# A change to a kernel

A Trainium2 kernel in raw Bass. Each change is traced through the code before it is run; then its result is given, and at the end why.

## The inputs

From the reference program:

~~~python
D_MODEL = 1024
BATCH = 1
SEQ = 512
DEPTH = 1
HEAD_DIM = 128
MIX_WIDTH = D_MODEL
GDN_WIDTH = MIX_WIDTH // 2
RET_WIDTH = MIX_WIDTH - GDN_WIDTH
GDN_HEADS = GDN_WIDTH // HEAD_DIM
RET_HEADS = RET_WIDTH // HEAD_DIM
SHORT_CONV = 4
FFN_CONV = 3
D_FF = ((8 * D_MODEL // 3 + 255) // 256) * 256
CHUNK = 64
RET_ROPE_BASE = 10000.0
EPS = 1e-6
IN_SPLITS = (GDN_WIDTH, GDN_WIDTH, GDN_WIDTH, GDN_WIDTH, GDN_HEADS, GDN_HEADS,
             RET_WIDTH, RET_WIDTH, RET_WIDTH, RET_WIDTH)
IN_COLS = 4 * GDN_WIDTH + 2 * GDN_HEADS + 4 * RET_WIDTH
DEPTH_2 = 2
HEAD_DIM_2 = 64
Q_HEADS = 8
KV_HEADS = 2
GROUP = Q_HEADS // KV_HEADS
ATTN_WIDTH = Q_HEADS * HEAD_DIM_2
KV_WIDTH = KV_HEADS * HEAD_DIM_2
WINDOW = 128
BLOCK = 128
POOL_WIDTH = D_MODEL - ATTN_WIDTH
POOL_WINDOWS = (2, 4, 8, 16)
POOL_GROUPS = len(POOL_WINDOWS)
POOL_GC = POOL_WIDTH // POOL_GROUPS
EVEN_IN = ATTN_WIDTH + 2 * KV_WIDTH + ATTN_WIDTH + POOL_WIDTH + POOL_WIDTH
CONV_WIDTH = D_MODEL
CONV_K = 31
def setup_inputs(seed=0):
    out = dict(first_inputs(seed))
    for name, value in second_inputs(seed + 1).items():
        if name != "x":
            out[name + "_2"] = value
    return out
def setup_inputs(seed=0):
    import zlib
    import numpy as np
    out = dict(_drawn_inputs(seed))
    spreads = {}
    factors = {'gdn_norm_w': 4.504, 'mlp_norm_w': 2.939, 'a_sinks_2': 3.802, 'c_ln_b_2': 4.766}
    for name, (base, spread) in spreads.items():
        noise = np.random.default_rng([zlib.crc32(name.encode()), seed]).standard_normal(out[name].shape)
        drawn = base * np.exp(spread * noise) if base else spread * noise
        out[name] = __import__('jax').numpy.asarray(drawn.astype(out[name].dtype))
    for name, factor in factors.items():
        out[name] = (out[name] * factor).astype(out[name].dtype)
    return out
~~~

## The kernel

This version passes the check below. Parts that the changes do not touch are left out, as marked.

~~~python
import math
from contextlib import ExitStack
import numpy as np
import concourse.bass as bass
from concourse import mybir
P = 128
S = 512
D = 1024
KT = D // P
NB = S // P
H = 4
GW = H * P
# ... lines 13 to 26 left out
MUL, ADD, SUB = ALU.mult, ALU.add, ALU.subtract
# ... lines 28 to 35 left out
U1, U2, U3, U4, U5, U6, U7, U8 = 0, 32, 40, 84, 108, 126, 134, 158
UNITS = 166
M1, M2, M3, M4, M5, M6, M7, M8 = 0, 32, 40, 84, 92, 110, 118, 142
# ... lines 39 to 45 stand in the diff
        n += 3 if U6 <= 2 * q < U7 else 2
    return n
def acc_round(st):
    return st - (st > 6)
def build(nc, a, const, out):
    ctx = ExitStack()
    with ctx:
        base = (nc.sbuf_base + 31) // 32 * 32
        def at(name, shape, dt, off):
            return nc.alloc_sbuf_tensor_at(name, shape, dt, offset=base + off)
        def sem(name):
            return ctx.enter_context(nc.semaphore(name))
        RAW = at("raw", [P, 2, KT, 256], F32, 0)
        WH = at("w_hi", [P, 4, 4, P], F32R, 16384)
        WL = at("w_lo", [P, 4, 4, P], F32R, 24576)
        XA = at("x_a", [P, KT, 2, S], F32R, 32768)
        AR = 65536
        G = 204800
        IDENT = at("ident", [P, P], F32, G)
        ONES = at("ones", [P, P], F32, G + 512)
        RSTD = at("rstd", [P, S], F32, G + 1024)
# ... lines 67 to 71 left out
        RCOL = at("rstd_col", [P, NB], F32, G + 7200)
        CB = at("const_bias", [P, 4], F32, G + 7232)
# ... lines 74 to 76 left out
        RV = at("ret_v", [P, H, NB, P], F32, AR + 24576)
# ... lines 78 to 114 left out
        BETA = SM[:, 3, :]
# ... lines 116 to 123 left out
        RES = at("res", [P, KT, S], F32, AR)
        XB = at("x_b", [P, KT, 2, S], F32R, AR + 16384)
# ... lines 126 to 133 left out
        A3 = AR + 49152
        QS = at("q_s", [P, 4, S], F32, A3)
        KS = at("k_s", [P, S], F32, A3 + 8192)
        VS = at("v_s", [P, NB, P], F32, A3 + 10240)
        GA = at("ga", [P, 4, S], F32, A3 + 12288)
        GB = at("gb", [P, 4, S], F32, A3 + 20480)
# ... lines 140 to 145 left out
        UPD = at("u_pad", [P, 3, S + 16], F32, A3 + 75776)
        ITAB = at("inv_cnt", [P, 4, 16], F32, A3 + 82112)
        AS = at("att_small", [P, 8, 8], F32, A3 + 82368)
        SINK = at("sink", [P, QH], F32, A3 + 82624)
        SQ3 = at("sq3", [P, 2, S], F32, A3 + 82656)
        Y = at("y", [P, KT, S], F32, A3 + 57344)
        YT = at("y_t", [P, 2, S], F32, A3 + 75776)
        GPW = S + CK - 1
        GLU = at("glu", [P, KT, GPW], F32, A3)
        CV = at("conv", [P, KT, S], F32, A3 + 17344)
        GT3 = at("gate3", [P, KT, S], F32, A3 + 57344)
# ... lines 157 to 163 stand in the diff
        w_hi, w_lo = sem("w_hi_ready"), sem("w_lo_ready")
        half_done = sem("half_done")
        bank_free = sem("bank_free")
        op_src, op_hi, op_lo = sem("op_src"), sem("op_hi"), sem("op_lo")
        sq_ready, acc_done = sem("sq_ready"), sem("acc_done")
        stat_filled, rstd_ready = sem("stat_filled"), sem("rstd_ready")
        dchain, achain, gchain = sem("dve_step"), sem("act_step"), sem("pool_step")
        x_in, c_in, out_done = sem("x_in"), sem("const_in"), sem("out_done")
# ... lines 172 to 177 left out
        abt_filled, abt_ready, rcol_ready = sem("abt_filled"), sem("abt_ready"), sem("rcol_ready")
# ... lines 179 to 207 left out
        diag_ready, glu_ready = sem("tap_diag_ready"), sem("glu_ready")
        cv_filled, cv_ready = sem("conv_part_filled"), sem("conv_ready")
# ... lines 210 to 216 stand in the diff
        def vec(name, k=0):
            c = VEC_AT[name] + k
            return VEC[:, c:c + 1]
        @block.sync
        def _(sp):
# ... lines 222 to 228 stand in the diff
                    sp.dma_start(RAW[:, slot, k0:k0 + kn, :], rows(w, r0 + k0 * P, kn, c0)) \
                        .then_inc(raw_in[slot], 16)
            for b in range(NB):
                sp.dma_start(XTOK[:, b, :], a["x"][0, b * P:(b + 1) * P, :]).then_inc(x_in, 16)
            sp.dma_start(IDENT[:, :], const["ident"]).then_inc(c_in, 16)
# ... lines 234 to 244 left out
            w_in = a["w_in"][0]
# ... lines 246 to 253 left out
            sp.dma_start(ROWS[0:124, 4, :], dc[124:248, :]).then_inc(c_in, 16)
# ... lines 255 to 257 left out
            sp.dma_start(ALD[:, 0:4], a["gdn_a_log"][0].rearrange("(a n) -> a n", a=1)
                         .broadcast_to([P, 4])).then_inc(c2_in, 16)
            sp.dma_start(ALD[:, 4:8], a["gdn_dt_bias"][0].rearrange("(a n) -> a n", a=1)
                         .broadcast_to([P, 4])).then_inc(c2_in, 16)
            sp.dma_start(MASK[:, :], const["masks"]).then_inc(c2_in, 16)
            sp.dma_start(CS[:, :, :], const["cos_sin"]).then_inc(c2_in, 16)
            sp.dma_start(DR[:, :, :], const["ret_decay"]).then_inc(c2_in, 16)
            R = 4 * GW + 8
            starts = [512, 768, 0, 256, 1024, 1280, R + 1024, R + 1280, R, R + 512, R + 256, R + 768,
# ... lines 267 to 273 stand in the diff
                c0 = (p - 16) * 256
                for k0, r0 in ((0, GW), (4, 0)):
                    sp.dma_start(RAW[:, p % 2, k0:k0 + 4, :], rows(w_out, r0, 4, c0)) \
                        .then_inc(raw_in[p % 2], 16)
                if p == 17:
                    sp.wait_ge(op_lo, 16)
                    for b in range(NB):
                        sp.dma_start(XTOK2[:, b, :], a["x"][0, b * P:(b + 1) * P, :]).then_inc(x2_in, 16)
            w_up = a["w_up"][0]
            with sp.Fori(0, 11) as i:
                for s in range(2):
                    sp.wait_ge(w_lo, i * 8 + 4 * (U3 // 2 + s - 1))
# ... lines 286 to 293 left out
            for p in range(U5 // 2, U6 // 2):
                free_slot(p)
                j = p - U5 // 2
                if j in (0, 1, 3, 4):
                    c0 = (0 if j < 2 else 768) + 128 * ((j + 1) % 2 if j > 2 else j)
# ... lines 299 to 304 left out
                if j == 0:
                    sp.wait_ge(half_done, 2 * U5)
                    sp.dma_start(ALI[:, :, :], const["alibi"]).then_inc(ali_in, 16)
                    sp.dma_start(PW[:, :, :], a["b_pool_w_2"][0].rearrange("g c d -> c g d")) \
                        .then_inc(ali_in, 16)
                    sp.dma_start(ITAB[:, :, :], const["inv_cnt"]).then_inc(ali_in, 16)
                    sp.dma_start(SINK[:, :], a["a_sinks_2"][0].rearrange("(a n) -> a n", a=1)
                                 .broadcast_to([P, QH])).then_inc(ali_in, 16)
            w6 = a["ab_w_out_2"][0]
            for p in range(U6 // 2, U7 // 2):
                free_slot(p)
                c0 = (p - U6 // 2) * 256
                for kv in range(2):
                    sp.dma_start(RAW[kv * 64:(kv + 1) * 64, p % 2, 0:4, :],
                                 w6[kv * 256:(kv + 1) * 256, c0:c0 + 256]
# ... lines 320 to 350 stand in the diff
        def ring_half(w, n):
            w = w[:, n % 4, 0:half_k(n), :]
            return w.rearrange("p k (v d) -> p k v d", v=2) if by_heads(n) else w
        @block.gpsimd
        def _(gp):
            def split_lo(n, later=0):
                gp.wait_ge(w_hi, later + n + 1)
                nc.gpsimd.tensor_tensor(ring_half(WL, n), raw_half(n), f32(ring_half(WH, n)), SUB) \
                    .then_inc(w_lo, 1)
            def unit(u):
                split_lo(2 * u)
                split_lo(2 * u + 1)
# ... lines 363 to 397 left out
            for u in range(U4, UNITS):
                unit(u)
                k = u - U7 - 2
                if 0 <= k < KT:
                    if k == 0:
                        gp.wait_ge(half_done, 2 * U7)
                        gp.wait_ge(par_ready, 4)
                    n0, n1 = sum(PE_TAPS[:k]), sum(PE_TAPS[:k + 1])
                    nc.gpsimd.tensor_tensor(DG[:, n0:n1, :],
                                            IDENT[:, :].unsqueeze(1).broadcast_to([P, n1 - n0, P]),
                                            DCW[:, CK - (n1 - n0):CK, k].unsqueeze(2)
                                            .broadcast_to([P, n1 - n0, P]), MUL).then_inc(diag_ready, 1)
        @block.scalar
        def _(act):
            steps = [0]
            def step(ins):
                steps[0] += 1
# ... lines 415 to 421 stand in the diff
                    act.wait_ge(raw_in[p % 2], 16 * loads_before(p))
                    if n >= 4:
                        act.wait_ge(half_done, n - 3)
                else:
                    act.wait_ge(raw_in[p % 2], i * 32 + 16 * loads_before(p))
# ... lines 427 to 434 stand in the diff
                if k >= 2:
                    if st == 6:
                        act.wait_ge(ln_added, k - 1)
                    else:
                        act.wait_ge(acc_done, 8 * acc_round(st) + k - 1)
                nc.scalar.activation(dst, src, ACT.Square).then_inc(sq_ready, 1)
            def stat(st):
                if st == 6:
                    act.wait_ge(ln_added, KT)
                else:
                    act.wait_ge(stat_filled, acc_round(st) + 1)
                step(nc.scalar.activation(RSTD[:, :], PS[:, 6 if st == 6 else 7, :], ACT.Ln,
                                          bias=CB[:, 0:1], scale=1.0 / D))
                nc.scalar.activation(RSTD[:, :], RSTD[:, :], ACT.Exp, scale=-0.5).then_inc(rstd_ready, 1)
# ... lines 449 to 460 left out
            def values(c):
                act.wait_ge(tok_filled, 2 * c + 2)
                for h in range(H):
                    nc.scalar.activation(VB[:, h, :], PS[:, 5, h * P:(h + 1) * P], ACT.Copy,
                                         scale=BETA[:, 4 * c + h:4 * c + h + 1]).then_inc(tokv_ready, 1)
# ... lines 466 to 487 left out
            for u in range(U1, U2):
# ... lines 489 to 545 left out
                if u == 29:
                    act.wait_ge(bank_free, M1 + 28)
# ... lines 548 to 553 left out
                if u == 31:
                    weights_t(3)
# ... lines 556 to 561 stand in the diff
            act.wait_ge(o_ready, 4)
            nc.scalar.activation(RR[:, :, :], KQ[:, :, 1, :], ACT.Square).then_inc(rsq_ready, 1)
            act.wait_ge(rssq_filled, 3)
            step(nc.scalar.activation(RR[:, :, :], MX, ACT.Ln, bias=CB[:, 0:1], scale=1.0 / P))
            nc.scalar.activation(RR[:, :, :], RR[:, :, :], ACT.Exp, scale=-0.5).then_inc(rr_ready, 1)
            act.wait_ge(bank_free, M1 + 32)
            nc.scalar.activation(GT[:, 4:8, :], GT[:, 4:8, :], ACT.Silu).then_inc(gate_done, 1)
            for h in range(H):
                act.wait_ge(op_src, 12 + h + 1)
                operand_hi(KQ[:, h, 1, :], XA[:, 4 + h, 0, :], 1.0)
            def from_residual(k):
                act.wait_ge(bank_free, M2 + k + 1)
# ... lines 574 to 586 left out
            with act.Fori(0, 11) as i:
                for j in range(4):
# ... lines 589 to 593 left out
                    else:
                        act.wait_ge(ff_prod, i * 2 + j - 1)
                        nc.scalar.activation(ACTS[:, bass.ds(i * 2 + (j - 2), 1), 0, :]
                                             .rearrange("p a s -> p (a s)"), PRODF[:, j - 2, :], ACT.Copy) \
                            .then_inc(ff_hi, 1)
            for u in range(U4, U5 + 1):
                if u > U4 and (u - U4) % 6 == 0:
                    for k in (2 * ((u - U4) // 6) - 2, 2 * ((u - U4) // 6) - 1):
                        act.wait_ge(bank_free, M4 + k + 1)
# ... lines 603 to 608 stand in the diff
                operand_hi(RES[:, k, :], XA[:, k, 0, :], vec("pre0", k))
                square(3, k, RES[:, k, :], SQ3[:, k % 2, :])
            def probs(j):
                act.wait_ge(sc_ready, j + 1)
                lo = P if j < 2 else 0
                for t in range(4):
                    nc.scalar.activation(SB[:, j % 2, t, lo:256], SB[:, j % 2, t, lo:256], ACT.Exp,
                                         bias=AS[:, 1, t:t + 1], accum_out=AS[:, 2, t:t + 1]) \
                        .then_inc(p_exp, 1)
                nc.scalar.activation(AS[:, 3, 0:4], AS[:, 3, 0:4], ACT.Exp).then_inc(p_exp, 1)
            for u in range(U5, U6):
                splits(u)
# ... lines 621 to 626 stand in the diff
                    nc.scalar.activation(PTS[:, :, lo:2, :],
                                         PS[:, 6:8, :].rearrange("p b (t w i) -> p (b t) w i", t=2, w=2)
                                         [:, :, lo:2, :], ACT.Copy).then_inc(pt_ready, 1)
                if 0 <= j < 8:
                    probs(j)
                if 1 <= j <= 8:
                    b, kv = (j - 1) // 2, (j - 1) % 2
                    act.wait_ge(ov_filled, j)
                    nc.scalar.activation(MIXF[kv * HD2:(kv + 1) * HD2, 0:4, b * P:(b + 1) * P],
                                         PS[kv * HD2:(kv + 1) * HD2, 6, :]
                                         .rearrange("p (t i) -> p t i", t=4), ACT.Copy).then_inc(ov_taken, 1)
                if j == 9:
                    act.wait_ge(py_filled, 1)
                    for g in range(4):
                        nc.scalar.activation(PL[:, g, :], MX[:, g, :], ACT.Copy,
                                             scale=vec("pool_scale", g)).then_inc(py_taken, 1)
                    act.wait_ge(bank_free, M5 + 10)
                    nc.scalar.activation(GA[:, :, :], GA[:, :, :], ACT.Silu).then_inc(gate_done, 1)
                if j == 10:
                    for t in range(4):
                        act.wait_ge(op_src, 24 + t + 1)
                        operand_hi(MIXF[:, t, :], XB[:, t, 0, :], 1.0)
                if j >= 9:
# ... lines 650 to 655 stand in the diff
                act.wait_ge(op_src, 28 + g + 1)
                operand_hi(MIXF[:, 4 + g, :], XB[:, 4 + g, 0, :], 1.0)
            for u in range(U6, U7):
                splits(u)
                k = u - U6
# ... lines 661 to 666 stand in the diff
            for k in range(KT):
                act.wait_ge(op_src, 32 + k + 1)
                operand_hi(RES[:, k, :], XA[:, k, 0, :], vec("pre1", k))
                square(5, k, RES[:, k, :], SQ3[:, k % 2, :])
            stat(5)
            for u in range(U7, U8):
                splits(u)
                j = u - U7
                if j < 16 and j % 4 >= 2:
# ... lines 676 to 681 stand in the diff
            for k in range(KT):
                act.wait_ge(cm_taken, k + 1)
                square(6, k, CV[:, k, :], CT[:, k % 2, :])
            stat(6)
            for k in range(KT + 1):
                if k < KT:
                    act.wait_ge(ln_in, k + 1)
                    nc.scalar.activation(CV[:, k, :], CV[:, k, :], ACT.Silu, bias=vec("ln_b", k)) \
                        .then_inc(ln_done, 1)
# ... lines 691 to 710 stand in the diff
            steps = [0]
            late = [None]
            def step(ins):
                steps[0] += 1
# ... lines 715 to 721 stand in the diff
                    .then_inc(op_lo, 1)
            def accumulate(st, k, sq):
                n = 8 * acc_round(st) + k
                dve.wait_ge(sq_ready, 8 * st + k + 1)
                if k == 0:
                    v.tensor_copy(ACC[:, :], sq).then_inc(acc_done, 1)
                else:
                    dve.wait_ge(acc_done, n)
                    v.tensor_tensor(ACC[:, :], ACC[:, :], sq, ADD).then_inc(acc_done, 1)
# ... lines 731 to 823 left out
            for u in range(U1, U2):
# ... lines 825 to 871 left out
                if u == 16:
# ... lines 873 to 879 left out
                    v.scalar_tensor_tensor(out=T[:, :, :], in0=T[:, :, :], scalar=-1.0,
                                           in1=IDENT[:, :].unsqueeze(1).broadcast_to([P, 16, P]),
                                           op0=MUL, op1=ADD).then_inc(t2_ready, 1)
                if 18 <= u <= 23:
                    level(u - 18)
                if u in RET_GAP:
# ... lines 886 to 902 stand in the diff
                    v.tensor_tensor(GT[:, u - 24, :], PS[:, u % 4, :], RSTD[:, :], MUL).then_inc(bank_free, 1)
                if u == 1:
# ... lines 905 to 1012 left out
            def pool(g):
                src = UPD[:, 0, :]
                for i in range(g + 1):
                    dst = UPD[:, 1 + i % 2, :]
                    sh = 1 << i
                    step(v.tensor_tensor(dst[:, 16:], src[:, 16:], src[:, 16 - sh:16 + S - sh], ADD))
                    src = dst
                step(v.scalar_tensor_tensor(out=PL[:, g, :], in0=src[:, 16:], scalar=0.5 ** (g + 1),
                                            in1=UPD[:, 0, 16:], op0=MUL, op1=SUB))
                step(v.tensor_tensor(src[:, 16:32], src[:, 16:32], ITAB[:, g, :], MUL))
                v.tensor_tensor(PL[:, g, 0:16], src[:, 16:32], UPD[:, 0, 16:32], SUB).then_inc(pool_ready, 1)
            dve.wait_ge(ali_in, 64)
# ... lines 1025 to 1048 stand in the diff
                if n == 16:
                    dve.wait_ge(ov_taken, 8)
                    dve.wait_ge(gate_done, 3)
                    for t in range(4):
                        v.tensor_tensor(MIXF[:, t, :], MIXF[:, t, :], GA[:, t, :], MUL).then_inc(op_src, 1)
                    for t in range(4):
                        operand_lo(32 + t, MIXF[:, t, :], XB[:, t, 1, :], XB[:, t, 0, :])
            dve.wait_ge(py_taken, 4)
            for g in range(5):
                if g < 4:
                    dve.wait_ge(gate_done, 4 + g)
# ... lines 1060 to 1073 stand in the diff
                        accumulate(5, q, SQ3[:, q % 2, :])
            for k in range(KT):
                tile_done(U6 + k)
                v.tensor_copy(Y[:, k, :], PS[:, (M6 + k) % 4, :]).then_inc(bank_free, 1)
# ... lines 1078 to 1084 stand in the diff
            def taps(n, tiles):
                for _ in range(n):
                    if tap_at[0] == len(todo) or todo[tap_at[0]][0] >= tiles:
# ... lines 1088 to 1101 left out
            for u in range(U7, U8):
# ... lines 1103 to 1106 left out
                bank = PS[:, (M7 + n) % 4, :]
                dst = ABUF[:, n % 4, :] if n < 16 else GT3[:, n - 16, :]
# ... lines 1109 to 1124 left out
            for k in range(KT):
                v.scalar_tensor_tensor(out=CV[:, k, :], in0=PS[:, 7, :], scalar=-1.0 / D, in1=CV[:, k, :],
                                       op0=MUL, op1=ADD).then_inc(cm_taken, 1)
            dve.wait_ge(rstd_ready, 7)
            dve.wait_ge(gate_done, 16 - 1)
            for k in range(KT + 2):
                if k < KT:
                    v.scalar_tensor_tensor(out=CV[:, k, :], in0=CV[:, k, :], scalar=vec("ln_g", k),
                                           in1=RSTD[:, :], op0=MUL, op1=MUL).then_inc(ln_in, 1)
                if 1 <= k <= KT:
                    dve.wait_ge(ln_done, k)
                    v.tensor_tensor(CV[:, k - 1, :], CV[:, k - 1, :], GT3[:, k - 1, :], MUL) \
# ... lines 1137 to 1149 stand in the diff
            def operand(f):
                pe.wait_ge(op_hi, f + 1)
                pe.wait_ge(op_lo, f + 1)
            def three(out, w_hi_, w_lo_, x_hi_, x_lo_, first, last):
                mm(out, w_hi_, x_hi_, start=first, stop=False)
                mm(out, w_hi_, x_lo_, start=False, stop=False)
                return mm(out, w_lo_, x_hi_, start=False, stop=last)
            def half_unit(n, out, X, k0, kn, first, last, fill=None, later=None):
                for s_ in (w_hi, w_lo):
                    pe.wait_ge(s_, n + 1 if later is None else later + (n + 1))
                for k in range(kn):
                    if fill is not None:
                        operand(8 * fill + k0 + k)
                    ins = three(out, WH[:, n % 4, k, :], WL[:, n % 4, k, :],
# ... lines 1164 to 1187 stand in the diff
            def rstd_columns(n):
                pe.wait_ge(rstd_ready, n)
                for b in range(NB):
                    ins = mm(PS[:, 6, b:b + 1], RSTD[0:1, b * P:(b + 1) * P], ONES[0:1, 0:1],
                             start=True, stop=True)
                return ins
# ... lines 1194 to 1304 left out
            def ret_ssq(r):
# ... lines 1306 to 1308 left out
                for h in range(2):
                    ins = mm(PS[:, 4 + h, :], ONES[:, :], RR[:, 2 * r + h, :], start=True, stop=True)
# ... lines 1311 to 1317 stand in the diff
                    stat(0)
                if u == 3:
                    pe.wait_ge(ab_split, 2)
                    pe.wait_ge(rstd_ready, 1)
                    for k in range(KT):
                        ins = three(PS[0:8, 7, :], ABH[:, k, :], ABL[:, k, :], XA[:, k, 0, :], XA[:, k, 1, :],
# ... lines 1324 to 1429 left out
            with pe.Fori(0, 2) as i:
                for j in range(12):
                    g, t, o = j // 2 % 3, j % 2, j // 6
                    m = M4 + 2 * o + t
                    if g == 0:
                        pe.wait_ge(bank_free, i * 4 + (m - 3))
                    kn = 4 if g < 2 else 3
                    for hf in range(2):
                        half_unit(2 * (U4 + j) + hf, PS[:, m % 4, :], ACTS, 8 * g + kn * hf, kn,
                                  g == 0 and hf == 0, g == 2 and hf == 1, later=i * 24)
            stat(2)
            def probs_t(j):
# ... lines 1442 to 1447 stand in the diff
                                 SB[:, j % 2, t, w * P:(w + 1) * P], IDENT[:, :])
                ins.then_inc(pt_filled, 1)
# ... lines 1450 to 1460 left out
            def values(j):
# ... lines 1462 to 1464 left out
                for w in range(0 if b else 1, 2):
                    ins = mm(PS[r, 6, :], VS[:, b - 1 + w, r], PTS[:, :, w, :],
                             start=(w == (0 if b else 1)), stop=(w == 1))
# ... lines 1468 to 1485 stand in the diff
                    scores(j)
                if 1 <= j <= 8:
# ... lines 1488 to 1510 left out
                             start=(t == 0), stop=(t == n - 1))
                ins.then_inc(cv_filled, 1)
# ... lines 1513 to 1521 stand in the diff
            for k in range(KT):
                pe.wait_ge(cv_ready, k + 1)
                ins = mm(PS[:, 7, :], ONES[:, :], CV[:, k, :], start=(k == 0), stop=(k == KT - 1))
            ins.then_inc(cm_filled, 1)
            for k in range(KT):
# ... lines 1527 to 1544 stand in the diff
    masks = [(i <= j).astype(f), (j < i).astype(f), ((i % 2 == 1) & (j == i - 1)).astype(f)]
    for level in range(6):
# ... lines 1547 to 1588 left out
~~~

## The check

Each version is built for the chip and then run in the instruction-level simulator with its race detector on. The run must end, and the outputs must be finite and agree with the reference within bounds. A version can fail by a data race, a semaphore race, a deadlock, NaN or inf, wrong values, a read of memory that it has not written, or a refusal by the build. The simulator fills memory that was never written with NaN and refuses most reads of bytes that still belong to an earlier tile.

## Change 1, to the kernel above

~~~diff
--- before.py
+++ after.py
@@ -39,7 +39,27 @@
 PAIRS = UNITS // 2
 FILL = {1: 0, 2: 1, 3: 2, 5: 3, 6: 4, 7: 5, 8: 6}
 PE_TAPS = [6, 6, 6, 6, 6, 6, 8, 8]
+REST_BANK = [4, 5, 7, 6]
 RET_GAP = [19, 20, 23, 24]
+QUADS = (U2, U5, U6, U7)
+WIDE = (12, U8, U8 + 4)
+def unit_half(n):
+    for q in QUADS:
+        if 0 <= n - 2 * q < 8:
+            return q + (n - 2 * q) % 4, (n - 2 * q) // 4
+    return n // 2, n % 2
+def halves_when_done(u):
+    for q in QUADS:
+        if 0 <= u - q < 4:
+            return 2 * q + 5 + u - q
+    for q in WIDE:
+        if 0 <= u - q < 4:
+            return 2 * q + 8
+    return 2 * u + 2
+def wide(u):
+    return any(0 <= u - q < 4 for q in WIDE)
+def split_when_free(p):
+    return 4 * p - 2 if 2 * (p - 2) in QUADS else 4 * (p - 1)
 def loads_before(p):
     n = 0
     for q in range(p % 2, p + 1, 2):
@@ -157,7 +177,9 @@
         DG = at("tap_diag", [P, sum(PE_TAPS), P], F32, AR + 16384)
         ABUF = at("a_buf", [P, 4, S], F32, A3 + 41920)
         CT = at("c_t", [P, 2, S], F32, A3 + 50112)
-        OTOK = at("out_tok", [P, NB, D], F32, A3 + 17344)
+        REST = at("x_by_token", [P, NB, D], F32, A3)
+        YTOK = at("y_by_token", [P, NB, D], F32, A3 + 57344)
+        WPOST = at("post_w", [P, D], F32, A3 + 75776)
         PS = ctx.enter_context(nc.psum_tensor("ps", [P, 8, S], F32))
         MX = PS[:, 4:8, :]
         raw_in = [sem("raw_in0"), sem("raw_in1")]
@@ -210,7 +232,10 @@
         ln_added = sem("ln_square_added")
         ln_in, ln_done = sem("ln_in"), sem("ln_silu")
         cm_filled, cm_taken = sem("mean_filled"), sem("mean_taken")
-        ot_filled, ot_ready = sem("out_t_filled"), sem("out_t_ready")
+        vt_filled, vt_ready = sem("att_v_filled"), sem("att_v_ready")
+        wpost_in, y_done, ysq_done = sem("post_w_in"), sem("y_block_done"), sem("y_squared")
+        yss_ready, ysd_ready = sem("y_sum_ready"), sem("y_deviation_ready")
+        rest_filled, rest_taken, ot_ready = sem("x_t_filled"), sem("x_t_taken"), sem("out_ready")
         block = ctx.enter_context(nc.Block())
         def f32(ap):
             return ap.bitcast(F32)
@@ -222,7 +247,12 @@
             def rows(w, r0, n, c0):
                 return w[r0:r0 + n * P, bass.ds(c0, 256)].rearrange("(k p) c -> p k c", p=P)
             def free_slot(p):
-                sp.wait_ge(w_lo, 4 * (p - 1))
+                sp.wait_ge(w_lo, split_when_free(p))
+            def wide_pair(p, w, r0, c0):
+                for k in (0, 2):
+                    sp.dma_start(RAW[:, p % 2, 2 * k:2 * k + 4, :].rearrange("p (k t) c -> p k (t c)", t=2),
+                                 w[r0 + k * P:r0 + (k + 2) * P, c0:c0 + 512]
+                                 .rearrange("(k p) c -> p k c", p=P)).then_inc(raw_in[p % 2], 16)
             def pair(p, slot, w, c0, r0=0, n=8):
                 m = n // 2
                 for k0, kn in ((0, m), (m, n - m)):
@@ -267,7 +297,10 @@
                       R + 1536, R + 1792, 1536, 1792]
             for p in range(2, 16):
                 free_slot(p)
-                pair(p, p % 2, w_in, starts[p])
+                if wide(2 * p):
+                    wide_pair(p, w_in, (p - 6) * 512, starts[6])
+                else:
+                    pair(p, p % 2, w_in, starts[p])
             w_out = a["w_out"][0]
             for p in range(16, 20):
                 free_slot(p)
@@ -320,31 +353,41 @@
                                  .rearrange("(t d) c -> d t c", d=HD2)).then_inc(raw_in[p % 2], 16)
                 sp.dma_start(RAW[:, p % 2, 4:8, :], rows(w6, 512, 4, c0)).then_inc(raw_in[p % 2], 16)
             w7 = a["c_w_in_2"][0]
-            with sp.Fori(0, 4) as i:
-                for s in range(2):
-                    sp.wait_ge(w_lo, i * 8 + 4 * (U7 // 2 + s - 1))
-                    pair(0, (U7 // 2 + s) % 2, w7, i * 256 + s * D)
+            for p in range(U7 // 2, U7 // 2 + 8):
+                free_slot(p)
+                j = p - U7 // 2
+                pair(p, p % 2, w7, (j // 2) * 256 + (j % 2) * D)
+                if j == 2:
+                    sp.wait_ge(op_src, 40)
+                    sp.dma_start(WPOST[:, :], a["post_norm_2"][1:2, :].broadcast_to([P, D])) \
+                        .then_inc(wpost_in, 16)
             for p in range(U7 // 2 + 8, U8 // 2):
                 free_slot(p)
                 pair(p, p % 2, w7, 2 * D + (p - U7 // 2 - 8) * 256)
             w8 = a["c_w_out_2"][0]
             for p in range(U8 // 2, PAIRS):
                 free_slot(p)
-                pair(p, p % 2, w8, (p - U8 // 2) * 256)
+                j = p - U8 // 2
+                wide_pair(p, w8, (j % 2) * 512, (j // 2) * 512)
             for b in range(NB):
-                sp.wait_ge(ot_ready, KT)
-                sp.dma_start(out[0, b * P:(b + 1) * P, :], OTOK[:, b, :]).then_inc(out_done, 16)
-            sp.wait_ge(out_done, 16 * NB)
+                for g in range(2):
+                    sp.wait_ge(ot_ready, 2 * b + g + 1)
+                    sp.dma_start(out[0, b * P:(b + 1) * P, g * 512:(g + 1) * 512],
+                                 YTOK[:, b, g * 512:(g + 1) * 512]).then_inc(out_done, 16)
+            sp.wait_ge(out_done, 32 * NB)
         def half_k(n):
-            u = n // 2
+            u = unit_half(n)[0]
             return 3 if U4 <= u < U5 and ((u - U4) // 2) % 3 == 2 else 4
         def by_heads(n):
-            u = n // 2
+            u = unit_half(n)[0]
             return U5 <= u < U5 + 4 or U5 + 6 <= u < U5 + 10
         def raw_half(n):
             kn = half_k(n)
-            r = RAW[:, (n // 4) % 2, kn * (n % 2):kn * (n % 2) + kn, :]
-            t = (n // 2) % 2
+            u, hf = unit_half(n)
+            if wide(u):
+                return RAW[:, (u // 2) % 2, 2 * (n % 4):2 * (n % 4) + 2, :].rearrange("p k (t c) -> p (k t) c", t=2)
+            r = RAW[:, (u // 2) % 2, kn * hf:kn * hf + kn, :]
+            t = u % 2
             if by_heads(n):
                 return r.rearrange("p k (v t d) -> p k v t d", v=2, t=2)[:, :, :, t, :]
             return r[:, :, t * P:(t + 1) * P]
@@ -415,7 +458,7 @@
                 ins.then_inc(achain, 1)
                 act.wait_ge(achain, steps[0])
             def split_hi(n, i=None):
-                p = n // 4
+                p = unit_half(n)[0] // 2
                 if n >= UNITS * 2:
                     return
                 if i is None:
@@ -427,8 +470,11 @@
                     act.wait_ge(half_done, i * 8 + n - 3)
                 nc.scalar.activation(ring_half(WH, n), raw_half(n), ACT.Copy).then_inc(w_hi, 1)
             def splits(u):
+                if u not in QUADS:
+                    split_hi(2 * u + 3)
+                split_hi(2 * u + 4)
+            def split_early(u):
                 split_hi(2 * u + 3)
-                split_hi(2 * u + 4)
             def operand_hi(src, dst, scale):
                 nc.scalar.activation(dst, src, ACT.Copy, scale=scale).then_inc(op_hi, 1)
             def square(st, k, src, dst):
@@ -556,6 +602,7 @@
                     new_values(3)
                     outputs(3)
             act.wait_ge(half_done, 2 * U2)
+            split_early(U2)
             for h in range(H):
                 act.wait_ge(op_src, 8 + h + 1)
                 operand_hi(RV[:, h, :, :].rearrange("p b i -> p (b i)"), XA[:, h, 0, :], 1.0)
@@ -603,6 +650,7 @@
                         square(2, k, RES[:, k, :], SQ4B[:, k % 2, :])
                 if u < U5:
                     splits(u)
+            split_early(U5)
             stat(2)
             for k in range(KT):
                 act.wait_ge(op_src, 16 + k + 1)
@@ -621,6 +669,10 @@
                 if u == U5:
                     stat(3)
                 j = u - (U5 + 6)
+                if j == 0:
+                    act.wait_ge(vt_filled, 1)
+                    nc.scalar.activation(VS[:, :, :], PS[:, 7, :].rearrange("p (b d) -> p b d", b=NB),
+                                         ACT.Copy).then_inc(vt_ready, 1)
                 if 1 <= j <= 8:
                     act.wait_ge(pt_filled, j)
                     lo = 1 if j - 1 < 2 else 0
@@ -650,6 +702,7 @@
                     g = j - 9
                     act.wait_ge(bank_free, M5 + 14 + g + 1)
                     nc.scalar.activation(GB[:, g, :], GB[:, g, :], ACT.Silu).then_inc(gate_done, 1)
+            split_early(U6)
             act.wait_ge(bank_free, M5 + 18)
             nc.scalar.activation(GB[:, 3, :], GB[:, 3, :], ACT.Silu).then_inc(gate_done, 1)
             for g in range(4):
@@ -661,6 +714,7 @@
                 if k >= 1:
                     act.wait_ge(bank_free, M6 + k)
                     square(4, k - 1, Y[:, k - 1, :], SQ3[:, (k - 1) % 2, :])
+            split_early(U7)
             act.wait_ge(bank_free, M6 + KT)
             square(4, KT - 1, Y[:, KT - 1, :], SQ3[:, 1, :])
             stat(4)
@@ -676,6 +730,7 @@
                     act.wait_ge(bank_free, M7 + j + 1)
                     nc.scalar.activation(ABUF[:, j % 4, :], ABUF[:, j % 4, :], ACT.Sigmoid) \
                         .then_inc(sig_done, 1)
+            split_hi(2 * U8 + 3)
             for k in range(KT):
                 act.wait_ge(bank_free, M7 + 16 + k + 1)
                 nc.scalar.activation(GT3[:, k, :], GT3[:, k, :], ACT.Silu).then_inc(gate_done, 1)
@@ -691,20 +746,34 @@
                 if k >= 1:
                     act.wait_ge(op_src, 40 + k)
                     operand_hi(CV[:, k - 1, :], XB[:, k - 1, 0, :], 1.0)
-            for u in range(U8, UNITS):
-                splits(u)
-                k = u - U8
-                if k >= 1:
-                    act.wait_ge(bank_free, M8 + k)
-                    square(7, k - 1, Y[:, k - 1, :], CT[:, (k - 1) % 2, :])
-            act.wait_ge(bank_free, M8 + KT)
-            square(7, KT - 1, Y[:, KT - 1, :], CT[:, 1, :])
-            stat(7)
-            for k in range(KT):
-                act.wait_ge(ot_filled, k + 1)
-                nc.scalar.activation(OTOK[:, :, k * P:(k + 1) * P],
-                                     PS[:, 4 + k % 4, :].rearrange("p (b f) -> p b f", b=NB), ACT.Copy) \
-                    .then_inc(ot_ready, 1)
+                if k >= 2:
+                    split_hi(2 * U8 + k + 2)
+            def x_by_token(k):
+                act.wait_ge(rest_filled, k + 1)
+                nc.scalar.activation(REST[:, :, k * P:(k + 1) * P],
+                                     PS[:, REST_BANK[k % 4], :].rearrange("p (b f) -> p b f", b=NB),
+                                     ACT.Copy).then_inc(rest_taken, 1)
+            def squares_by_token(g):
+                for b in range(NB):
+                    if b < NB - 1:
+                        act.wait_ge(y_done, 3 * g + b + 1)
+                    else:
+                        act.wait_ge(half_done, 2 * U8 + 8 * (g + 1))
+                    if 4 * g + b >= 2:
+                        act.wait_ge(ysq_done, 4 * g + b - 1)
+                    nc.scalar.activation(CT[:, b % 2, :], PS[:, (M8 + b) % 4, :], ACT.Square,
+                                         accum_out=AS[:, 0, 4 * g + b:4 * g + b + 1]).then_inc(ysq_done, 1)
+            for k in range(4):
+                x_by_token(k)
+            split_hi(2 * U8 + 11)
+            squares_by_token(0)
+            for k in range(4):
+                split_hi(2 * U8 + 12 + k)
+                x_by_token(4 + k)
+            squares_by_token(1)
+            act.wait_ge(yss_ready, 1)
+            nc.scalar.activation(AS[:, 2, 0:4], AS[:, 1, 0:4], ACT.Sqrt, bias=CB[:, 0:1], scale=1.0 / D) \
+                .then_inc(ysd_ready, 1)
         @block.vector
         def _(dve):
             v = nc.vector
@@ -715,7 +784,7 @@
                 ins.then_inc(dchain, 1)
                 dve.wait_ge(dchain, steps[0] if late[0] is None else late[0] + steps[0])
             def tile_done(u):
-                dve.wait_ge(half_done, 2 * (u + 1))
+                dve.wait_ge(half_done, halves_when_done(u))
             def operand_lo(f, src, dst_lo, dst_hi, scale=1.0):
                 dve.wait_ge(op_hi, f + 1)
                 v.scalar_tensor_tensor(out=dst_lo, in0=src, scalar=scale, in1=f32(dst_hi), op0=MUL, op1=SUB) \
@@ -886,17 +955,19 @@
                     ret_scores(RET_GAP.index(u))
                 if u in (24, 26, 28, 30):
                     keys((u - 24) // 2)
-                tile_done(u)
+                if not 12 <= u < 15:
+                    tile_done(u)
                 if u == 0:
                     dve.wait_ge(rstd_ready, 1)
                 if u < 12:
                     conv_tile(u)
-                elif u < 16:
-                    if u == 12:
-                        dve.wait_ge(rcol_ready, 1)
-                    v.tensor_tensor(RV[:, u - 12, :, :], PS[:, u % 4, :].rearrange("p (b d) -> p b d", b=NB),
-                                    RCOL[:, :].unsqueeze(2).broadcast_to([P, NB, P]), MUL) \
-                        .then_inc(bank_free, 1)
+                elif u < 15:
+                    pass
+                elif u == 15:
+                    dve.wait_ge(rcol_ready, 1)
+                    for b in range(NB):
+                        v.tensor_scalar(RV[:, :, b, :], PS[:, b, :].rearrange("p (h d) -> p h d", h=H),
+                                        RCOL[:, b:b + 1], None, MUL).then_inc(bank_free, 1)
                 elif u < 24:
                     rotate_tile(u)
                 else:
@@ -1025,24 +1096,15 @@
             for u in range(U5, U6):
                 n = u - U5
                 j = n - 6
-                if n == 1:
-                    dve.wait_ge(abt_filled, 2)
-                    v.tensor_copy(RCOL[:, :], PS[:, 6, 0:NB]).then_inc(rcol_ready, 1)
                 if 0 <= j < 8:
                     scores(j)
                 tile_done(u)
                 if n == 0:
                     dve.wait_ge(rstd_ready, 4)
                 bank = PS[:, (M5 + n) % 4, :]
-                if n == 5:
-                    dve.wait_ge(rcol_ready, 2)
-                    v.tensor_tensor(VS[:, :, :], bank.rearrange("p (b d) -> p b d", b=NB),
-                                    RCOL[:, :].unsqueeze(2).broadcast_to([P, NB, P]), MUL) \
-                        .then_inc(bank_free, 1)
-                else:
-                    dst = (QS[:, n, :] if n < 4 else KS[:, :] if n == 4 else GA[:, n - 6, :] if n < 10 else
-                           UPD[:, 0, 16:] if n < 14 else GB[:, n - 14, :])
-                    v.tensor_tensor(dst, bank, RSTD[:, :], MUL).then_inc(bank_free, 1)
+                dst = (QS[:, n, :] if n < 4 else KS[:, :] if n == 4 else SQ3[:, 0, :] if n == 5 else
+                       GA[:, n - 6, :] if n < 10 else UPD[:, 0, 16:] if n < 14 else GB[:, n - 14, :])
+                v.tensor_tensor(dst, bank, RSTD[:, :], MUL).then_inc(bank_free, 1)
                 if 10 <= n < 14:
                     dve.wait_ge(bank_free, M5 + n + 1)
                     pool(n - 10)
@@ -1060,14 +1122,14 @@
                     v.tensor_tensor(MIXF[:, 4 + g, :], PL[:, g, :], GB[:, g, :], MUL).then_inc(op_src, 1)
                 if g >= 1:
                     operand_lo(36 + g - 1, MIXF[:, 3 + g, :], XB[:, 3 + g, 1, :], XB[:, 3 + g, 0, :])
-            def post(st, name, f, yt, last):
+            def post(st, name, f, yt):
                 dve.wait_ge(rstd_ready, st + 1)
                 for k in range(KT + 1):
                     if k < KT:
                         step(v.scalar_tensor_tensor(out=yt[:, k % 2, :], in0=Y[:, k, :], scalar=vec(name, k),
                                                     in1=RSTD[:, :], op0=MUL, op1=MUL))
                         v.tensor_tensor(RES[:, k, :], RES[:, k, :], yt[:, k % 2, :], ADD).then_inc(op_src, 1)
-                    if k >= 1 and not last:
+                    if k >= 1:
                         q = k - 1
                         dve.wait_ge(op_src, 32 + k)
                         operand_lo(f + q, RES[:, q, :], XA[:, q, 1, :], XA[:, q, 0, :], vec("pre1", q))
@@ -1078,7 +1140,7 @@
                 if k >= 1:
                     accumulate(4, k - 1, SQ3[:, (k - 1) % 2, :])
             accumulate(4, KT - 1, SQ3[:, (KT - 1) % 2, :])
-            post(4, "post0", 40, YT, False)
+            post(4, "post0", 40, YT)
             step(v.memset(GLU[:, :, 0:CK - 1], 0.0))
             tap_at = [0]
             todo = [(k, i) for k in range(KT) for i in range(CK - PE_TAPS[k] + 1)]
@@ -1137,13 +1199,24 @@
                         .then_inc(op_src, 1)
                 if k >= 2:
                     operand_lo(48 + k - 2, CV[:, k - 2, :], XB[:, k - 2, 1, :], XB[:, k - 2, 0, :])
-            for k in range(KT):
-                tile_done(U8 + k)
-                v.tensor_copy(Y[:, k, :], PS[:, (M8 + k) % 4, :]).then_inc(bank_free, 1)
-                if k >= 1:
-                    accumulate(7, k - 1, CT[:, (k - 1) % 2, :])
-            accumulate(7, KT - 1, CT[:, 1, :])
-            post(7, "post1", 0, ABUF, True)
+            dve.wait_ge(wpost_in, 16)
+            for g in range(2):
+                for b in range(NB):
+                    dve.wait_ge(ysq_done, 4 * g + b + 1)
+                    v.tensor_tensor(YTOK[:, b, g * 512:(g + 1) * 512], PS[:, (M8 + b) % 4, :],
+                                    WPOST[:, g * 512:(g + 1) * 512], MUL).then_inc(bank_free, 1)
+            dve.wait_ge(ysq_done, 8)
+            v.tensor_tensor(AS[:, 1, 0:4], AS[:, 0, 0:4], AS[:, 0, 4:8], ADD).then_inc(yss_ready, 1)
+            dve.wait_ge(ysd_ready, 1)
+            step(v.reciprocal(AS[:, 3, 0:4], AS[:, 2, 0:4]))
+            dve.wait_ge(bank_free, M8 + 8)
+            dve.wait_ge(rest_taken, KT)
+            for b in range(NB):
+                for g in range(2):
+                    y = YTOK[:, b, g * 512:(g + 1) * 512]
+                    v.scalar_tensor_tensor(out=y, in0=y, scalar=AS[:, 3, b:b + 1],
+                                           in1=REST[:, b, g * 512:(g + 1) * 512],
+                                           op0=MUL, op1=ADD).then_inc(ot_ready, 1)
         @block.tensor
         def _(pe):
             mm, tr = nc.tensor.matmul, nc.tensor.transpose
@@ -1164,24 +1237,41 @@
                                 X[:, k0 + k, 0, :], X[:, k0 + k, 1, :],
                                 first and k == 0, last and k == kn - 1)
                 ins.then_inc(half_done, 1)
-            def unit(u, m, X, fill=None, later=None, mlater=None):
+            def unit(u, m, X, fill=None, later=None, mlater=None, midway=None):
+                for q in QUADS:
+                    if 0 <= u - q < 4:
+                        if u == q:
+                            for j in range(4):
+                                pe.wait_ge(bank_free, m + j - 3)
+                                half_unit(2 * q + j, PS[:, (m + j) % 4, :], X, 0, 4, True, False,
+                                          fill if j == 0 else None)
+                            if midway is not None:
+                                stat(midway)
+                        half_unit(2 * q + 4 + u - q, PS[:, m % 4, :], X, 4, 4, False, True,
+                                  fill if u == q else None)
+                        return
                 if m >= 4:
                     pe.wait_ge(bank_free, m - 3 if mlater is None else mlater + (m - 3))
                 out = PS[:, m % 4, :]
                 half_unit(2 * u, out, X, 0, 4, True, False, fill, later)
                 half_unit(2 * u + 1, out, X, 4, 4, False, True, fill, later)
-            def unit_by_token(u, m, X):
-                pe.wait_ge(bank_free, m - 3)
+            def wide_half(n, X, fill=None, last_of=None):
+                q0 = max(q for q in WIDE if q <= n // 2)
+                k = n - 2 * q0
+                m = q0 if q0 < U2 else M8 + q0 - U8
                 for s_ in (w_hi, w_lo):
-                    pe.wait_ge(s_, 2 * u + 2)
+                    pe.wait_ge(s_, n + 1)
+                if fill is not None:
+                    operand(8 * fill + k)
+                w, wl = (r[:, n % 4, :, :].rearrange("p t c -> p (t c)") for r in (WH, WL))
                 for b in range(NB):
-                    out = PS[:, m % 4, b * P:(b + 1) * P]
-                    for k in range(KT):
-                        r = (2 * u + k // 4) % 4
-                        xh, xl = (X[:, k, q, b * P:(b + 1) * P] for q in range(2))
-                        ins = three(out, xh, xl, WH[:, r, k % 4, :], WL[:, r, k % 4, :], k == 0, k == KT - 1)
-                        if b == NB - 1 and k % 4 == 3:
-                            ins.then_inc(half_done, 1)
+                    if k == 0:
+                        pe.wait_ge(bank_free, m + b - 3)
+                    xh, xl = (X[:, k, q, b * P:(b + 1) * P] for q in range(2))
+                    ins = three(PS[:, (m + b) % 4, :], xh, xl, w, wl, k == 0, k == KT - 1)
+                    if k == KT - 1 and b < NB - 1 and last_of is not None:
+                        ins.then_inc(last_of, 1)
+                ins.then_inc(half_done, 1)
             def stat(st):
                 pe.wait_ge(acc_done, 8 * (acc_round(st) + 1))
                 mm(PS[:, 7, :], ONES[:, :], ACC[:, :], start=True, stop=True).then_inc(stat_filled, 1)
@@ -1311,7 +1401,8 @@
                 ins.then_inc(rssq_filled, 1)
             for u in range(U1, U2):
                 if 12 <= u < 16:
-                    unit_by_token(u, u, XA)
+                    wide_half(2 * u, XA)
+                    wide_half(2 * u + 1, XA)
                 else:
                     unit(u, u, XA, fill=0 if u == 0 else None)
                 if u == 0:
@@ -1442,6 +1533,8 @@
                 pe.wait_ge(p_ready, j + 1)
                 if j >= 1:
                     pe.wait_ge(ov_taken, j)
+                else:
+                    pe.wait_ge(vt_ready, 1)
                 for t in range(4):
                     for w in range(1 if j < 2 else 0, 2):
                         ins = tr(PS[:, 6 + t // 2, (2 * (t % 2) + w) * P:(2 * (t % 2) + w + 1) * P],
@@ -1468,18 +1561,14 @@
                 ins.then_inc(ov_filled, 1)
             for u in range(U5, U6):
                 n = u - U5
-                if n == 5:
-                    unit_by_token(u, M5 + n, XA)
-                else:
-                    unit(u, M5 + n, XA, fill=3 if n == 0 else None)
-                if n == 0:
-                    stat(3)
-                if n == 1:
-                    rstd_columns(4).then_inc(abt_filled, 1)
+                unit(u, M5 + n, XA, fill=3 if n == 0 else None, midway=3)
                 j = n - 6
                 if j == 0:
                     pe.wait_ge(bank_free, M5 + 6)
-                    pe.wait_ge(rcol_ready, 2)
+                    pe.wait_ge(rstd_ready, 4)
+                    for b in range(NB):
+                        ins = tr(PS[:, 7, b * P:(b + 1) * P], SQ3[:, 0, b * P:(b + 1) * P], IDENT[:, :])
+                    ins.then_inc(vt_filled, 1)
                 if 1 <= j <= 8:
                     probs_t(j - 1)
                 if 0 <= j < 8:
@@ -1513,9 +1602,7 @@
             conv_after = {4 * (k // 2) + 4 + k % 2: k for k in range(KT - 2)}
             conv_after[20], conv_after[22] = KT - 2, KT - 1
             for n in range(24):
-                unit(U7 + n, M7 + n, XA, fill=5 if n == 0 else None)
-                if n == 0:
-                    stat(5)
+                unit(U7 + n, M7 + n, XA, fill=5 if n == 0 else None, midway=5)
                 if n in conv_after:
                     conv_part(conv_after[n])
             pe.wait_ge(rstd_ready, 6)
@@ -1527,18 +1614,24 @@
                 pe.wait_ge(sq_ready, 48 + k + 1)
                 ins = mm(PS[:, 6, :], ONES[:, :], CT[:, k % 2, :], start=(k == 0), stop=(k == KT - 1))
                 ins.then_inc(ln_added, 1)
-            for k in range(KT):
-                unit(U8 + k, M8 + k, XB, fill=6 if k == 0 else None)
-            stat(7)
-            for k in range(KT):
-                pe.wait_ge(op_src, 48 + k + 1)
+            def x_by_token(k):
                 if k >= 4:
-                    pe.wait_ge(ot_ready, k - 3)
-                if k == 3:
-                    pe.wait_ge(rstd_ready, 8)
+                    pe.wait_ge(rest_taken, k - 3)
                 for b in range(NB):
-                    ins = tr(PS[:, 4 + k % 4, b * P:(b + 1) * P], RES[:, k, b * P:(b + 1) * P], IDENT[:, :])
-                ins.then_inc(ot_filled, 1)
+                    ins = tr(PS[:, REST_BANK[k % 4], b * P:(b + 1) * P], RES[:, k, b * P:(b + 1) * P],
+                             IDENT[:, :])
+                ins.then_inc(rest_filled, 1)
+            pe.wait_ge(cm_taken, KT)
+            for k in range(3):
+                x_by_token(k)
+            pe.wait_ge(rstd_ready, 7)
+            x_by_token(3)
+            for g in range(2):
+                for k in range(KT):
+                    wide_half(2 * (U8 + 4 * g) + k, XB, fill=6 if g == 0 else None, last_of=y_done)
+                if g == 0:
+                    for k in range(4, KT):
+                        x_by_token(k)
 def constants():
     f = np.float32
     i, j = np.arange(P)[:, None], np.arange(P)[None, :]
~~~

### Trace

1. The diff, hunk by hunk.
- Helpers: `REST_BANK`, `QUADS` (32, 108, 126, 134), `WIDE` (12, 158, 162), `unit_half`, `halves_when_done`, `split_when_free`.
- `OTOK` gives way to `REST` (A3), `YTOK` (A3+57344), `WPOST` (A3+75776); new semaphores.
- Sync: `free_slot`, `wide_pair` for p = 6, 7, 79..82, the w7 loop unrolled, a `WPOST` load, eight output DMAs.
- `half_k`, `by_heads`, `raw_half`, `split_hi` use `unit_half`; `splits` skips 2u+3 at a quad; `split_early` issues it.
- ScalarE: `VS` copy from bank 7, `split_hi(319)` early, new tail (`REST`, `CT`, `AS`).
- VectorE: `tile_done`, `RV` from banks 0..3, V into `SQ3[:, 0]`, `post`, new tail.
- TensorE: quad `unit`, `wide_half`, transposes into bank 7, `rstd_columns(4)` removed, new tail.

2. RAW slots under quads, q = 32. Halves 64..67 map to units 32..35 with hf 0, halves 68..71 to the same units with hf 1. Pair 16 (slot 0) is read by halves 64, 65, 68, 69; pair 17 by 66, 67, 70, 71. Is slot 0 reloaded early? `split_when_free(18)` = 70 covers halves through 69. `split_when_free(19)` = 72 covers 71. `split_hi(66)` needs pair 17, whose `free_slot` needs `w_lo` ≥ 64, which does not depend on 66. The quads at 108, 126, 134 are also even, so the same arithmetic closes them.

3. Split order. `splits(31)` gives 65, 66; `split_early(32)` 67; `splits(32)` 68; `splits(33)` 69, 70. At the tail `splits(157)` gives 317, 318, then 319, then k = 2..8 gives 320..326, then 327, 328..331. Each half appears once and in order, so `w_hi` counts hold. `split_hi(2*U8+k+2)` waits `half_done` ≥ 315+k, meaning TensorE half 314+k, which needs operand k−2; its `operand_hi` was issued one trip earlier. No cycle arises.

4. `tile_done` counts. Quad unit q+j ends at half 2q+4+j, count 2q+5+j, matching. For u = 15, `halves_when_done` = 32, the last wide half 31. `wide_half(24)` waits `bank_free` ≥ 9..12 for banks 0..3; count 12 needs tile 11, count 24, already given. Unit 16 waits 13, the first `RV` increment, which frees bank 0; units 17..19 follow banks 1..3. Consistent.

5. Wide data. `wide_pair` puts row tile k at RAW indices 2k, 2k+1 as 512 columns. Half 24+k reads slot (u//2)%2, indices 2(n%4)..: k = 0..3 from pair 6 (rows 0..511), k = 4..7 from pair 7 (rows 512..1023). Columns start at `starts[6]` = R+1024, covering the former R+1024 and R+1280. Two DMAs per pair keep `loads_before`. For w8, j = 0, 1 give columns 0..511, j = 2, 3 columns 512..1023; slot 1 for half 316 equals 79 % 2. Each matmul writes 512 fp32, one bank, with `start` at k = 0 in a bank of its own.

6. V path. `SQ3[:, 0]` is written at n = 5 after the wait on `rstd_ready` ≥ 4, which follows `stat_filled` and all accumulates of stage 3, so the squares in `SQ3` are consumed. The transposes wait `bank_free` ≥ 98 (n = 5 done) and `rstd_ready` ≥ 4, so ScalarE has finished with bank 7. `probs_t(0)` waits `vt_ready`; `values` follows it. Scaling by `RSTD` before transposing equals the old column scaling. The removed waits on `rcol_ready` ≥ 2 and `abt_filled` ≥ 2 go with their increments. The banks used by `scores` are left out.

7. `midway` stats. `stat(3)` runs after halves 216..219 and needs `acc_done` ≥ 32; `split_hi(220)` needs `half_done` ≥ 217, met before it. In `stat(5)` ScalarE reaches its `stat` only needing TensorE halves 268..271, and 271 was split early. The units U2 and U6 default to no stat. No wait is circular in the printed lines.

8. `WPOST` spans A3+75776..79872, overlaying `YT` (and `UPD`). The load waits `op_src` ≥ 40, the last add in `post(4)`, which reads `yt[:, 1]`; the read of `yt[:, 0]` at k = 6 precedes the chained `step` at k = 7. `GT3` ends at 73728, below it. `DG` lies at AR+16384 for 52×512 bytes, below A3. Closed.

9. `REST` spans A3..A3+16384, overlaying `GLU` and ending below `CV` at 17344. Its first write follows `rest_filled`, behind `cm_taken` ≥ 8 and the `cv_ready` waits, so tap reads of `GLU` are finished. Banks: 4, 5, 7 after `cm_taken`, bank 6 after `rstd_ready` ≥ 7; k ≥ 4 waits `rest_taken` ≥ k−3 for the same bank. Earlier readers of banks 4 and 5 are in left-out lines. `YTOK` overlays `GT3`, whose VectorE reads feed `op_src`, `operand_hi` and the matmuls ahead of `ysq_done`.

10. Tail, banks 0..3. With M8 = 142 the banks are 2, 3, 0, 1 for b = 0..3. ScalarE squares block b after `y_done` ≥ 3g+b+1 (b = 3: `half_done` ≥ 324 or 332), while TensorE is writing other banks. VectorE reads the same bank only after `ysq_done` ≥ 4g+b+1, so the two readers do not meet; the Trainium skill, "PSUM — Partial Sum Buffer", counts read against read as a collision, and this wait removes it. For g = 1, m = 146 waits `bank_free` ≥ 143+b, the VectorE increment for block b. For g = 0 it waits 139..142, the last `GT3` tiles.

11. `CT` reuse. Within the tail `ysq_done` ≥ 4g+b−1 orders slot reuse. The first writes follow TensorE's LN matmuls reading `CT`, since `y_done` comes from later matmuls, which complete in order according to the Trainium skill, "TensorE: Matmul & The Clock Gate". `AS[:, 0]` columns 0..7 are each written once by `accum_out`, the form `probs` uses.

12. Final chain. The add waits `ysq_done` ≥ 8, `Sqrt` waits `yss_ready`, the reciprocal waits `ysd_ready` and is chained by `step`. `bank_free` ≥ 150 orders the in-place read of `YTOK`; `rest_taken` ≥ 8 orders `REST`. The order b, g gives `ot_ready` = 2b+g+1, as the DMAs expect; eight DMAs give 128 = 32×4. The value is y·w/sqrt(mean+eps) + residual.

13. Deadlock in the tail? `split_hi(327)` needs `half_done` ≥ 324, available; TensorE's `x_by_token(4..7)` needs `rest_taken` 1..4, issued earlier. `split_hi(328)` needs half 324, whose `bank_free` waits rest on `squares_by_token(0)`, issued before. Pair 81 needs `w_lo` ≥ 320 and pair 82 ≥ 324, both reachable.

14. No fault was found in the printed lines; left-out lines around banks 4, 5, 7 remain unverified. The riskiest new access is the transpose into bank 7 at j = 0, closed by `pe.wait_ge(rstd_ready, 4)` before and `pe.wait_ge(vt_ready, 1)` after. The forecast is a pass.

Verdict before the run: it passes the check (chance of passing: 62 in 100).

### Result

The version passed the check.

## Why change 1 passed

A near version failed with a data race:

~~~text
PsumBankConflict: PSUM bank conflict (core 0): Activation READ(ps) and the earlier DVE READ(ps) both use PSUM bank 2, partitions 0-31, and nothing orders them: the earlier instruction is DVE instruction #1015 and engine Activation is only synchronized with DVE instructions through #1014.
Prior Instruction I-4300 : DVE TensorTensor wait:S[y_block_done]>=1 out=[dt.float32@y_by_token_134_set:[[4096, 128], [1, 512]]] in=[dt.float32@ps_set+1024:[[4096, 128], [1, 512]], dt.float32@post_w_135_set:[[1024, 128], [1, 512]]] op=AluOpType.mult  update:S[bank_free]++1
[cut]
~~~

From that version to this one:

~~~diff
--- before.py
+++ after.py
@@ -760,4 +760,6 @@
                     else:
                         act.wait_ge(half_done, 2 * U8 + 8 * (g + 1))
+                    if 4 * g + b >= 2:
+                        act.wait_ge(ysq_done, 4 * g + b - 1)
                     nc.scalar.activation(CT[:, b % 2, :], PS[:, (M8 + b) % 4, :], ACT.Square,
                                          accum_out=AS[:, 0, 4 * g + b:4 * g + b + 1]).then_inc(ysq_done, 1)
@@ -1201,8 +1203,5 @@
             for g in range(2):
                 for b in range(NB):
-                    if b < NB - 1:
-                        dve.wait_ge(y_done, 3 * g + b + 1)
-                    else:
-                        tile_done(U8 + 4 * g)
+                    dve.wait_ge(ysq_done, 4 * g + b + 1)
                     v.tensor_tensor(YTOK[:, b, g * 512:(g + 1) * 512], PS[:, (M8 + b) % 4, :],
                                     WPOST[:, g * 512:(g + 1) * 512], MUL).then_inc(bank_free, 1)
@@ -1269,6 +1268,4 @@
                     if k == 0:
                         pe.wait_ge(bank_free, m + b - 3)
-                        if q0 == U8 + 4:
-                            pe.wait_ge(ysq_done, b + 1)
                     xh, xl = (X[:, k, q, b * P:(b + 1) * P] for q in range(2))
                     ins = three(PS[:, (m + b) % 4, :], xh, xl, w, wl, k == 0, k == KT - 1)
~~~

The most fragile place is the new tail, where ScalarE and VectorE both read the same accumulated bank `PS[:, (M8 + b) % 4, :]`: ScalarE to square it with `accum_out`, VectorE to multiply it by `WPOST`. With M8 = 142 the banks are 2, 3, 0, 1.

The rule comes from the Trainium skill, "PSUM — Partial Sum Buffer": two different engines on one bank and quadrant at once collide, reads against reads included, and on trn2 this raises an error and can return wrong data.

In the near version VectorE waited only on TensorE's signal (`y_done` for b < 3, `half_done` for b = 3), the same signal ScalarE waits on, so both readers were released together. The message shows it: I-4300, the multiply into `y_by_token`, waits `S[y_block_done]>=1` and reads bank 2, which is g = 0, b = 0. The Activation read is cut from the message; the only printed ScalarE read of bank 2 that the same count releases is the `Square` in `squares_by_token(0)`.

The passing version has `dve.wait_ge(ysq_done, 4 * g + b + 1)`, so VectorE reads only after the square completes. The chain TensorE, ScalarE, VectorE also lets `bank_free` cover both readers, so the dropped `pe.wait_ge(ysq_done, b + 1)` is not needed: at g = 1 TensorE waits for 143 + b, the VectorE increment for that bank.

The trace in hindsight. The forecast was right. Step 10 decided it: banks 2, 3, 0, 1, the `ysq_done` wait between the two readers, and `bank_free` ≥ 143 + b all recount. 

Step 14 ranked the bank 7 transposes as riskiest; the near version shows the fault met in practice was the shared read of step 10. Steps 6 and 9 rested on left-out lines for the banks of `scores` and the earlier readers of banks 4 and 5, and step 9 on them for the `GLU` tap reads behind `cv_ready`; the pass settles these for the simulator only. Step 11 did not test whether `accum_out` starts from zero on reused `AS` columns; the values agreed in the simulator.

To carry over. When a change gives one PSUM bank and quadrant two readers on different engines, check that one reader is ordered after the other's completion, as here by a wait on its semaphore, or by a chain of waits through another engine; both waiting on the matmul's semaphore does not order them. Then check that the signal freeing the bank for TensorE covers both reads.
